# Hybrid layer with S5, HGRN and mLSTM branches and gated feed-forward

A Trainium2 kernel in Tile, and a series of changes to it. Each change is traced through the code, then its result is given.

The kernel works on 256 tokens of a 2048-wide residual and streams the large weight matrices through `run_jobs`. Each job is loaded by DMA into a `raw` tile, and `split` cuts its parts into a high and a low F32R tile, `wh` on ScalarE and `wl` on VectorE, with three slots per tag. TensorE multiplies them with the equally split activations into the PSUM banks `mp`, and the evacuations returned by each part are stepped one part later. Generators for the norms and the three branches are advanced by `pump` between the matmuls, steered by the modelled engine times in `Clock`. `manual_schedule` keeps the written order, and Tile adds the semaphores and the waits for slots.

## The inputs

The reference program's inputs, by name, type and shape:

~~~text
x: float32 [1, 256, 2048]
mix_norm: float32 [1, 2048]
w_in: float32 [1, 2048, 12040]
s5_lam_re: float32 [1, 32, 64]
s5_lam_im: float32 [1, 32, 64]
s5_log_dt: float32 [1, 32]
s5_b_re: float32 [1, 32, 64, 16]
s5_b_im: float32 [1, 32, 64, 16]
s5_c_re: float32 [1, 32, 16, 64]
s5_c_im: float32 [1, 32, 16, 64]
s5_d: float32 [1, 512]
s5_w_glu: float32 [1, 512, 512]
s5_b_glu: float32 [1, 512]
hg_lower_bounds: float32 [1, 768]
hg_norm: float32 [1, 768]
ml_conv_w: float32 [1, 4, 768]
ml_conv_b: float32 [1, 768]
ml_w_qk: float32 [1, 4, 192, 384]
ml_b_ig: float32 [1, 4]
ml_b_fg: float32 [1, 4]
ml_norm: float32 [1, 768]
w_branch: float32 [1, 2048, 2048]
w_out: float32 [1, 2048, 2048]
ffn_norm: float32 [1, 2048]
ffn_w_up: float32 [1, 2048, 11264]
ffn_conv_w: float32 [1, 3, 11264]
ffn_conv_b: float32 [1, 11264]
ffn_w_down: float32 [1, 5632, 2048]
final_norm: float32 [2048]
~~~

## The kernel

This version passes the check below. Parts that the changes do not touch are left out, as marked.

~~~python
import math
from contextlib import ExitStack
import numpy as np
import concourse.bass as bass
import concourse.tile as tile
from concourse import mybir
from concourse._compat import with_exitstack
F32 = mybir.dt.float32
F32R = mybir.dt.float32r
I32 = mybir.dt.int32
AF = mybir.ActivationFunctionType
ALU = mybir.AluOpType
MULT, ADD, SUB, MAX, MIN = ALU.mult, ALU.add, ALU.subtract, ALU.max, ALU.min
LN_EXP = "natural_log_exp_and_others"
TABLES = {AF.Ln: 1, AF.Exp: 1, AF.Sigmoid: 2, AF.Silu: 3, AF.Gelu_apprx_tanh: 4}
P = 128
T = 256
D = 2048
KT = D // P
NT = 2
EPS = 1e-6
S5W, HW, MW = 512, 768, 768
HEADS = 6
MH, MD = 4, 192
FF = 5632
FT = FF // P
RAW = 2112
COLS = {}
def _columns():
    at = 0
    for name, n in (("mix", KT), ("lre", 16), ("lim", 16), ("ldt", 16), ("ffn", KT), ("fin", KT),
                    ("s5d", 4), ("bglu", 4), ("lb", 6), ("hgn", 6), ("cw", 24), ("cb", 6), ("mln", 6),
                    ("fw", 3 * 2 * FT), ("fb", 2 * FT), ("gb", 2)):
        COLS[name] = (at, n)
        at += n
    return at
NCOL = _columns()
class Clock:
    def __init__(self):
        self.t = {"pe": 0.0, "act": 0.0, "dve": 0.0, "pool": 0.0}
        self.table = None
    def run(self, eng, after, cost):
        self.t[eng] = max(self.t[eng], after + 0.07) + cost
        return self.t[eng]
def width(ap):
    n = 1
    for s in ap.shape[1:]:
        n *= s
    return n
@with_exitstack
def hybrid_trunk(ctx: ExitStack, tc: tile.TileContext, a, dbg=None, stop=None):
    nc = tc.nc
    ctx.enter_context(tc.manual_schedule())
    pool = ctx.enter_context(tc.tile_pool(name="sb", bufs=1))
    psum = ctx.enter_context(tc.tile_pool(name="ps", bufs=1, space=bass.MemoryType.PSUM))
    ck = Clock()
    POWERS_AT, SCALED_AT = 34.0, 45.0
    ready = {}
    def sb(shape, dt, tag, bufs=1, name=None):
        return pool.tile(shape, dt, tag=tag, bufs=bufs, name=name or tag)
    def page(i, shape, dt=F32, name=None):
        return pool.tile(shape, dt, tag=f"pg{i}", bufs=1, name=name or f"pg{i}")
    def scratch(shape=(P, T), dt=F32, name="tk"):
        return pool.tile(list(shape), dt, tag="tk", bufs=8, name=name)
    def small(shape, name, dt=F32, bufs=1):
        return pool.tile(list(shape), dt, tag="sm_" + name, bufs=bufs, name=name)
    def main_ps():
        return psum.tile([P, 512], F32, tag="mp", bufs=4, name="mp")
    opened = []
    def ring():
        opened.append([psum.tile([P, 512], F32, tag="xp", bufs=4, name="xp"), False])
        return opened[-1][0]
    def side(n=1):
        while not all(opened[k - 4][1] for k in range(len(opened), len(opened) + n) if k >= 4):
            yield "wait"
        got = []
        for _ in range(n):
            got.append(ring())
        return got if n > 1 else got[0]
    def shut(*banks):
        for b in banks:
            for o in opened[-8:]:
                if o[0] is b:
                    o[1] = True
    def act(out, in_, func, after=0.0, **kw):
        nc.scalar.activation(out=out, in_=in_, func=func, **kw)
        table = TABLES.get(func)
        load = 1.28 if table not in (None, ck.table) else 0.0
        ck.table = table or ck.table
        return ck.run("act", after, 0.18 + 0.00086 * width(in_) + 0.1 * len(kw) + load)
    def cost(eng, n, per):
        return (0.2 if n <= 64 else 0.15 + per * n) if eng == "dve" else 0.35 if n <= 64 else 0.3 + 2 * per * n
    def tt(out, in0, in1, op, after=0.0, eng="dve"):
        e = nc.vector if eng == "dve" else nc.gpsimd
        e.tensor_tensor(out=out, in0=in0, in1=in1, op=op)
        return ck.run(eng, after, cost(eng, width(out), 0.00104))
    def ts(out, in0, s1, op0, s2=None, op1=None, after=0.0, eng="dve"):
        e = nc.vector if eng == "dve" else nc.gpsimd
        if op1 is None:
            e.tensor_scalar(out=out, in0=in0, scalar1=s1, scalar2=None, op0=op0)
        else:
            e.tensor_scalar(out=out, in0=in0, scalar1=s1, scalar2=s2, op0=op0, op1=op1)
        return ck.run(eng, after, cost(eng, width(out), 0.0008))
    def stt(out, in0, s, in1, op0, op1, after=0.0):
        nc.vector.scalar_tensor_tensor(out=out, in0=in0, scalar=s, in1=in1, op0=op0, op1=op1)
        return ck.run("dve", after, cost("dve", width(out), 0.00104))
    def scan(out, d0, d1, init, op0, op1, after=0.0):
        nc.vector.tensor_tensor_scan(out=out, data0=d0, data1=d1, initial=init, op0=op0, op1=op1)
        return ck.run("dve", after, 0.13 + 0.00215 * width(out))
    def mm(out, lhsT, rhs, start, stop, after=0.0):
        nc.tensor.matmul(out, lhsT, rhs, start=start, stop=stop)
        n = width(rhs)
        t = ck.t["pe"]
        cost = 0.004 + 0.000445 * n if lhsT.dtype == F32R else max(0.224, 0.00168 * n)
        if after <= t:
            after = t - 0.07
        return ck.run("pe", after, cost)
    def transpose(out, in_, ident, after=0.0):
        nc.tensor.transpose(out, in_, ident)
        return ck.run("pe", max(after, ck.t["pe"]) - 0.07, 0.11)
    def f32(ap):
        return ap.bitcast(F32)
    def bc(ap, shape):
        return ap.broadcast_to(shape)
    def rsqrt_steps(v, shape, tag, bufs=1):
        r, w = small(shape, tag + "_r", bufs=bufs), small(shape, tag + "_w", bufs=bufs)
        nc.scalar.preload_act_table_set(LN_EXP)
        t = act(w, v, AF.Ln)
        t = act(r, w, AF.Exp, scale=-0.5, after=t)
        yield from until("dve", t)
        stt(w, r, -0.5, r, MULT, MULT)
        tt(w, w, v, MULT)
        return r, stt(r, w, 1.5, r, ADD, MULT)
    cols = sb([P, NCOL], F32, "cols")
    ident = sb([P, P], F32, "ident")
    ones = sb([P, P], F32, "ones")
    eps = sb([P, 1], F32, "eps")
    def col(name, i=0, n=1):
        at, _ = COLS[name]
        return cols[:, at + i:at + i + n]
    HX = sb([P, 2, KT, T], F32R, "HX")
    HH, HL = HX[:, 0], HX[:, 1]
    R1 = sb([P, T], F32, "R1")
    ACC = sb([P, T], F32, "ACC")
    r1c = sb([P, NT], F32, "r1c")
    def half(i, name):
        return pool.tile([P, 8, T], F32, tag=f"m8{i}", bufs=1, name=name)
    jobs = []
    def add_job(src, ncol, subs, need=None, before=None):
        jobs.append(dict(src=src, ncol=ncol, subs=subs, need=need, before=before))
        return jobs[-1]
    def load(job, part=None):
        if "raw" not in job:
            job["raw"] = sb([P, RAW], F32, "raw", bufs=3)
        for i, (c0, n) in enumerate(job.get("pieces") or [(0, job["ncol"])]):
            if part is None or i == part:
                nc.sync.dma_start(out=job["raw"][:, c0:c0 + n], in_=job["src"][:, c0:c0 + n])
    def split(job, c0, n):
        raw = job["raw"]
        wh = sb([P, RAW // 2], F32R, "wh", bufs=3)
        wl = sb([P, RAW // 2], F32R, "wl", bufs=3)
        t = act(wh[:, :n], raw[:, c0:c0 + n], AF.Copy)
        t = tt(wl[:, :n], raw[:, c0:c0 + n], f32(wh[:, :n]), SUB, after=t)
        return wh, wl, t
    gens = []
    margin = [0.0]
# ... lines 167 to 184 left out
    def drain(name, key=None):
        def open_yet():
            return key not in ready if key else any(g[0] == name for g in gens)
        margin[0] = 0.0
        while open_yet():
            before = dict(ck.t)
            pump(upto=name)
            if before == ck.t and open_yet():
                late = max(ck.t.values())
                if min(ck.t.values()) < late:
                    ck.t = dict.fromkeys(ck.t, late)
                else:
                    raise RuntimeError(f"{name} waits for what never comes")
        margin[0] = MARGIN
    def until(eng, t):
        while ck.t[eng] < t + (margin[0] if eng == "pe" else 0.0):
            yield "wait"
    def wait_for(*names):
        while not all(n in ready for n in names):
            yield "wait"
        return max(ready[n] for n in names)
    LOAD, SPLIT, LEAD, MARGIN = 3, 2, 2.25, 0.6
    FIRST = (6.0, 8.5, 9.6, 10.4, 13.0, 15.5, 18.5, 21.0, 24.0, 26.5, 28.5, 31.0)
    def run_jobs():
        subs = [(j, k) for j, job in enumerate(jobs) for k in range(len(job["subs"]))]
        loaded = [2]
        parts = {}
        late = []
        def load_to(j):
            while loaded[0] <= min(j, len(jobs) - 1):
                load(jobs[loaded[0]])
                loaded[0] += 1
        def split_to(i):
            while len(parts) <= min(i, len(subs) - 1):
                j, k = subs[len(parts)]
                job = jobs[j]
                load_to(j)
                c0, n, _ = job["subs"][k]
                parts[len(parts)] = split(job, c0, n)
        def step_all(its):
            left = []
            for it in its:
                try:
                    next(it)
                    left.append(it)
                except StopIteration:
                    pass
            return left
        yield load_to, split_to
        load_to(LOAD - 1)
        split_to(SPLIT - 1)
        for i, (j, k) in enumerate(subs):
            job = jobs[j]
            if k == 0 and job["need"]:
                drain(*job["need"])
            if k == 0 and job["before"]:
                job["before"]()
            if job.get("flush") == k:
                while late:
                    late = step_all(late)
            for e in ("act", "dve"):
                ck.t[e] = max(ck.t[e], ck.t["pe"])
            split_to(i + SPLIT)
            load_to(j + LOAD - 1)
            wh, wl, t = parts[i]
            parts[i] = None
            ck.t["pe"] = max(ck.t["pe"], FIRST[i] if i < len(FIRST) else t)
            work = job["subs"][k][2](wh, wl)
            first, evac = True, None
            while evac is None:
                try:
                    next(work)
                except StopIteration as end:
                    evac = end.value or []
                if first:
                    late = step_all(late)
                    first = False
                pump()
            late += [f() for f in evac]
        while late:
            late = step_all(late)
    def form_a(src, moving, evac, nk=KT, need=None, before=None, flush=False, early=False, wide=False):
        st = {}
        def finish():
            yield from evac(st["ps"].rearrange("p (x t) -> p x t", x=2) if wide else st["ps"][:, :T])
            if early:
                shut(st["ps"])
        def sub(k0, n, first, last):
            def fn(wh, wl):
                if first:
                    st["ps"] = ring() if early else main_ps()
                ps = st["ps"][:, :T]
                both = st["ps"].rearrange("p (x t) -> p x t", x=2)
                for k in range(n):
                    if k == n // 2:
                        yield
                    w_h, w_l = wh[:, k * P:(k + 1) * P], wl[:, k * P:(k + 1) * P]
                    b, e = first and k == 0, last and k == n - 1
                    x = moving(k0 + k)
                    if not wide:
                        mm(ps, w_h, x[:, 0], b, False)
                        mm(ps, w_h, x[:, 1], False, False)
                        mm(ps, w_l, x[:, 0], False, e)
                    elif e:
                        mm(ps, w_l, x[:, 0], False, False)
                        mm(both, w_h, x, False, True)
                    else:
                        mm(both, w_h, x, b, False)
                        mm(ps, w_l, x[:, 0], False, False)
                if last:
                    return [finish]
            return fn
        at = 0
        for c0 in range(0, nk, 16):
            m = min(16, nk - c0)
            subs = []
            for s0 in range(0, m, 8):
                n = min(8, m - s0)
                subs.append((s0 * P, n * P, sub(c0 + s0, n, c0 + s0 == 0, c0 + s0 + n == nk)))
            job = add_job(src[:, at:at + m * P], m * P, subs, need if c0 == 0 else None, before if c0 == 0 else None)
            if flush and c0 + m == nk:
                job["flush"] = len(subs) - 1
            at += m * P
    def form_b(src2, evac, n=T, need=None):
        st = {}
        def sub(k0, first, last):
            def fn(wh, wl):
                if first:
                    st["ps"] = [main_ps(), main_ps()]
                for k in range(4):
                    if k == 2:
                        yield
                    w_h, w_l = wh[:, k * n:(k + 1) * n], wl[:, k * n:(k + 1) * n]
                    b, e = first and k == 0, last and k == 3
                    for i in range(NT):
                        hi, lo = HH[:, k0 + k, i * P:(i + 1) * P], HL[:, k0 + k, i * P:(i + 1) * P]
                        ps = st["ps"][i][:, :n]
                        mm(ps, hi, w_h, b, False)
                        mm(ps, hi, w_l, False, False)
                        mm(ps, lo, w_h, False, e)
                if last:
                    return [lambda i=i: evac(st["ps"][i][:, :n], i) for i in range(NT)]
            return fn
        for c in range(2):
            add_job(src2[c], 8 * n, [(s * 4 * n, 4 * n, sub(8 * c + 4 * s, c + s == 0, c + s == 2)) for s in range(2)],
                    need=need if c == 0 else None)
    def first_products(w, evacs):
        st = {}
        def sub(g, ms):
            def fn(wh, wl):
                if g == 0:
                    for m in ms:
                        st[m] = main_ps()
                for j, m in enumerate(ms):
                    if j:
                        yield
                    ps = st[m][:, :T]
                    for i, (x, k) in enumerate([(x, k) for x in (0, 2, 1) for k in range(4)]):
                        c = (j * 4 + k) * P
                        mm(ps, (wl if x == 2 else wh)[:, c:c + P], HX[:, x % 2, 4 * g + k, :], g == 0 and i == 0,
                           g == 3 and i == 11)
                yield
                if g == 3:
                    return [lambda m=m: evacs[m](st[m][:, :T]) for m in ms]
            return fn
        for g in range(4):
            per = 1 if g == 0 else 2
            job = add_job(w[g], 2048, [(m * 512, per * 512, sub(g, range(m, m + per))) for m in range(0, 4, per)])
            job["pieces"] = [(c, n) for c, n, _ in job["subs"]]
    def h_parts(k):
        return HX[:, :, k, :]
    def pairs(x):
        return x.rearrange("p (t x) -> p x t", x=2)
    def total(out, ps):
        t = act(out, ps[:, 1], AF.Copy, after=ck.t["pe"] - 2.6)
        return tt(out, ps[:, 0], out, ADD, after=t)
    v = {}
    def project():
        w = a["w_in"]
        n = 0
        def evac_u(m):
            def f(ps):
                yield from wait_for("r1")
                if m == 0:
                    v["u"] = page(7, [P, 4, T], name="u")
                ready[f"u{m}"] = tt(v["u"][:, m, :].rearrange("p (x t) -> p x t", x=2), pairs(ps), pairs(R1), MULT,
                                    after=ck.t["pe"] - 2.6)
            return f
        def evac_act(key, pg, m, count, func):
            def f(ps):
                yield from wait_for("r1")
                if m == 0:
                    v[key] = page(pg, [P, count, T], name=key)
                x = scratch(name="pr")
                tt(x, ps, R1, MULT, after=ck.t["pe"] - 2.6)
                yield
                ready[f"{key}{m}"] = act(v[key][:, m, :], x, func)
            return f
        def evac_tok(key, pg, c, func):
            def f(ps, i):
                yield from wait_for("r1")
                if c == 0 and i == 0:
                    v[key] = page(pg, [P, NT, HW], name=key)
                ready[f"{key}{c}{i}"] = act(v[key][:, i, c * T:(c + 1) * T], ps, func, scale=r1c[:, i:i + 1],
                                            after=ck.t["pe"] - 2.6)
            return f
        def evac_cx(m):
            def f(ps):
                yield from wait_for("r1")
                if m == 0:
                    v["cx"] = page(4, [P, 6, T + 3], name="cx")
                    nc.vector.memset(v["cx"][:, :, 0:3], 0.0)
                ready[f"cx{m}"] = tt(v["cx"][:, m, 3:], ps, R1, MULT, after=ck.t["pe"] - 2.6)
            return f
        def evac_v(c):
            def f(ps, i):
                yield from wait_for("r1")
                if c == 0 and i == 0:
                    v["v"] = page(5, [P, NT, MH, MD + 1], name="v")
                    nc.vector.memset(v["v"][:, :, :, MD:MD + 1], 1.0)
                    v["gif"] = small([P, NT, 8], "gif")
                if c == 0:
                    ready[f"gif{i}"] = act(v["gif"][:, i, :], ps[:, T:T + 8], AF.Copy, scale=r1c[:, i:i + 1])
                at = c * T
                while at < (c + 1) * T:
                    h, o = divmod(at, MD)
                    m = min(MD - o, (c + 1) * T - at)
                    ready[f"v{c}{i}"] = act(v["v"][:, i, h, o:o + m], ps[:, at - c * T:at - c * T + m], AF.Copy,
                                            scale=r1c[:, i:i + 1], after=ck.t["pe"] - 2.6)
                    at += m
            return f
        first_products(w, [evac_u(m) for m in range(4)])
        n += 4
        for m in range(6):
            form_a(w[n], h_parts, evac_act("f", 0, m, 6, AF.Sigmoid), early=m < 2); n += 1
        jobs[6]["need"], jobs[6]["flush"] = ["r1"], 0
        for m in range(6):
            form_a(w[n], h_parts, evac_act("q", 1, m, 6, AF.Silu)); n += 1
        for c in range(3):
            form_b([w[n], w[n + 1]], evac_tok("V", 2, c, AF.Copy)); n += 2
        for m in range(6):
            form_a(w[n], h_parts, evac_cx(m)); n += 1
        form_b([a["w_vg"][0], a["w_vg"][1]], evac_v(0), T + 8)
        for c in range(1, 3):
            form_b([w[n], w[n + 1]], evac_v(c)); n += 2
        tail = n
        n += 12
        return n, tail, evac_tok
    def project_tail(n, evac_tok):
        w = a["w_in"]
        for key, pg, func in (("og", 3, AF.Silu), ("o", 6, AF.Sigmoid)):
            for c in range(3):
                form_b([w[n], w[n + 1]], evac_tok(key, pg, c, func), need=["hg", "hgl"] if c == 0 and key == "og" else None)
                n += 2
    def t16(name, dt=F32):
        return small([P, 16], "s5_" + name, dt)
    def s5_modulus():
        lre, lim = col("lre", 0, 16), col("lim", 0, 16)
        den, dw = t16("den"), t16("dw")
        tt(den, lre, lre, MULT)
        tt(dw, lim, lim, MULT)
        tt(den, den, dw, ADD)
        nc.vector.reciprocal(out=dw, in_=den)
        tt(den, den, dw, MULT)
        ts(den, den, -1.0, MULT, 2.0, ADD)
        tden = tt(den, den, dw, MULT)
        v["den"] = (den, tden)
    def s5_parameters():
# ... lines 453 to 466 left out
        def gt(*k, **kw):
            return tt(*k, eng="pool", **kw)
        def gs(*k, **kw):
            return ts(*k, eng="pool", **kw)
        def over(x, n):
            return bc(x.unsqueeze(1), [P, n, 16])
        def less(r, x, n, parts, m):
            z = small([P, 4, 16], "s5_z")
            gt(z[:, :m], over(n, m), parts, MULT)
            for i in range(m):
                gt(r, x if i == 0 else r, z[:, i], SUB)
# ... lines 478 to 543 left out
        CB = page(13, [P, 1536], name="s5c")
        CM = page(15, [P, 1024 + P], name="s5ca")
        BA = page(11, [P, 1536], name="s5ba")
# ... lines 547 to 551 left out
    def s5():
# ... lines 553 to 555 left out
        H = T // 2
# ... lines 557 to 577 left out
        def times(out, x, s):
            sr, si = (bc(y.unsqueeze(1).unsqueeze(3), [P, 2, 16, 32]) for y in s)
            tt(z, x, si, MULT, after=SCALED_AT)
            yield
            tt(out, x, sr, MULT)
            yield
# ... lines 584 to 644 left out
        def emit_bu(q):
            yield from wait_for(f"u{q}")
            yield from stack(q)
            us, as_, bs, t = stacked[q]
            yield from until("pe", t)
            banks = yield from side(2)
            out = [b.rearrange("p (b t) -> p b t", b=4) for b in banks]
            for r in range(2):
                for b in range(4):
                    mm(out[r][:, b, :], as_[:, r, b, :], us[:, b, :H], True, False)
                    mm(out[r][:, b, :], bs[:, r, b, :], us[:, b, H:], False, True)
            return banks, out
# ... lines 657 to 668 left out
        def skip():
            bank, yps, q, t = v.pop("ypre")
            yield from until("dve", t)
            yield stt(yg[:, q, :], yg[:, q, :], col("s5d", q), yps, MULT, ADD)
            shut(bank)
# ... lines 674 to 739 left out
    def hgrn():
# ... lines 741 to 771 left out
        SC = page(10, [P, 12, P], name="sc")
        EB = [page(p, [P, 2, 6 * P], name="hge") for p in (11, 3)]
        KB = [page(p, [P, 12, P], name="kp") for p in (12, 6)]
        SXM = page(13, [P, 6 * P + 7 * 64], name="sx")
        SX = SXM[:, :6 * P].rearrange("p (h t) -> p h t", t=P)
# ... lines 777 to 792 left out
        def halves(x, B):
            return x.rearrange("p (n r b) -> p n r b", r=2, b=B)
        for lev in range(8):
            B = 1 << lev
            n = N6 // (2 * B)
            E, KP = EB[lev % 2], KB[lev % 2]
# ... lines 799 to 914 left out
    def ml_conv():
        for m in range(6):
            yield from wait_for(f"cx{m}")
            cx = v["cx"]
            cv = scratch(name="cv")
            t = act(cv, cx[:, m, 3:], AF.Identity, scale=col("cw", 4 * m + 3), bias=col("cb", m), after=ready[f"cx{m}"])
            yield from until("dve", t)
            for j in range(3):
                t = stt(cv, cx[:, m, j:j + T], col("cw", 4 * m + j), cv, MULT, ADD)
            yield from until("act", t)
            ready[f"ca{m}"] = act(cx[:, m, 3:], cv, AF.Silu)
            yield
    def ml_gates():
# ... lines 928 to 962 left out
        A = ig
# ... lines 964 to 1043 left out
    def ml_end():
        yield from wait_for(*[f"ml{h}" for h in range(MH)])
        yield from to_channels(v["yct"], "mln", 2, 3, "yc")
        ready["yc"] = ck.t["dve"]
    merged = {}
    def gate_tile(src, m, key, at=None, wide=False):
        def evac(ps):
            if at is None:
                s = scratch(name="gate")
            else:
                if key == "a" and m == 4:
                    yield from wait_for("us2")
                if (m - 4 if key == "a" else m) % 6 == 0:
                    merged["page", m // 6] = page(at[m // 6], [P, 6, T], name="gates")
                s = merged["page", 0 if key == "a" else m // 6][:, m % 6, :]
            merged[key, m] = s
            if wide:
                total(s, ps)
                tt(s, s, R1, MULT)
            else:
                tt(s, ps, R1, MULT, after=ck.t["pe"] - 2.6)
            yield
            act(s, s, AF.Sigmoid)
        form_a(src, h_parts, evac, wide=wide)
    def branch_job(src, ms, nk, key, need):
        subs = []
        per = max(1, 8 // nk)
        for s0 in range(0, len(ms), per):
            group = ms[s0:s0 + per]
            def fn(wh, wl, group=group):
                yh, yl = v["y" + key + "h"], v["y" + key + "l"]
                out = []
                yield
                for j, m in enumerate(group):
                    ps = main_ps()[:, :T]
                    for k in range(nk):
                        c = (j * nk + k) * P
                        mm(ps, wh[:, c:c + P], yh[:, k, :], k == 0, False)
                        mm(ps, wh[:, c:c + P], yl[:, k, :], False, False)
                        mm(ps, wl[:, c:c + P], yh[:, k, :], False, k == nk - 1)
                    out.append(lambda ps=ps, m=m: evac(ps, m))
                return out
            subs.append((s0 * nk * P, len(group) * nk * P, fn))
        def evac(ps, m):
            s = merged.pop((key, m))
            if key == "a":
                if m % 8 == 0:
                    merged["t", m // 8] = half(m // 8, "merged")
                ready[f"ba{m}"] = tt(merged["t", m // 8][:, m % 8, :], ps, s, MULT, after=ck.t["pe"] - 2.6)
                return
            dst = merged["t", m // 8][:, m % 8, :]
            tt(s, ps, s, MULT, after=ck.t["pe"] - 2.6)
            t = tt(dst, dst, s, ADD)
            yield
            if key == "c":
                if m == 0:
                    v["m"] = [page(p, [P, 2, 3, T], F32R, name="m") for p in (7, 10, 11, 12, 13, 14)]
                x = m_parts(m)
                t = act(x[:, 0], dst, AF.Copy, after=t)
                yield
                tt(x[:, 1], dst, f32(x[:, 0]), SUB, after=t)
        add_job(src, len(ms) * nk * P, subs, need=need)
    def m_parts(k):
        return v["m"][k // 3][:, :, k % 3, :]
    def squares(x, m):
        sq = scratch(name="sq")
        t = act(sq, x, AF.Square)
        if m == 0:
            nc.gpsimd.tensor_copy(out=ACC, in_=sq)
            ck.run("pool", t, 0.3)
        elif m < KT - 1:
            tt(ACC, ACC, sq, ADD, eng="pool", after=t)
        return sq
    def row_stats(terms):
        bank = yield from side()
        ps = bank[:, :T]
        for i, x in enumerate(terms):
            mm(ps, ones, x, i == 0, i == len(terms) - 1)
        yield
        r, var, w = scratch(name="rs"), scratch(name="var"), scratch(name="rw")
        t = act(w, ps, AF.Ln, scale=1.0 / D, bias=eps[:, 0:1], after=ck.t["pe"])
        ts(var, ps, 1.0 / D, MULT, EPS, ADD, after=ck.t["pe"])
        shut(bank)
        t = act(r, w, AF.Exp, scale=-0.5, after=t)
        yield
        stt(w, r, -0.5, r, MULT, MULT, after=t)
        tt(w, w, var, MULT)
        stt(R1, w, 1.5, r, ADD, MULT)
    def table_for_ln():
        nc.scalar.preload_act_table_set(LN_EXP)
    def w_out_tiles():
        def before():
            v["x"] = []
            for i in range(2):
                v["x"].append(half(i, "x2"))
                nc.gpsimd.dma_start(out=v["x"][i], in_=a["x"][:, 8 * i:8 * i + 8, :])
            ready.pop("r1")
        def evac(m):
            def f(ps):
                x = v["x"][m // 8][:, m % 8, :]
                t = tt(x, x, ps[:, 0], ADD, after=ck.t["pe"] - 2.6)
                t = tt(x, x, ps[:, 1], ADD)
                yield
                act(HH[:, m, :], x, AF.Copy, scale=col("ffn", m))
                sq = squares(x, m)
                yield
                stt(HL[:, m, :], x, col("ffn", m), f32(HH[:, m, :]), MULT, SUB)
                if m == KT - 1:
                    def stats(t=ck.t["act"]):
                        yield from until("pe", t)
                        yield from row_stats([ACC, sq])
                        ready["r2"] = ck.t["dve"]
                    gens.append(("r1", stats()))
            return f
        for m in range(KT):
            form_a(a["w_out"][m], m_parts, evac(m), before=before if m == 0 else table_for_ln if m == 8 else None, flush=m == 0,
                   wide=True)
    gp = {}
    def ffn_up():
        def conv(ps, ch, keep):
            yield from wait_for("r2")
            up, y = scratch(name="up"), scratch(name="upc")
            total(up, ps)
            tt(up, up, R1, MULT)
            yield
            act(y, up, AF.Identity, scale=col("fw", 3 * ch + 2), bias=col("fb", ch))
            yield
            stt(y[:, 1:], up[:, :T - 1], col("fw", 3 * ch + 1), y[:, 1:], MULT, ADD)
            stt(y[:, 2:], up[:, :T - 2], col("fw", 3 * ch), y[:, 2:], MULT, ADD)
            yield
            keep["y"] = y
        def evac_a(j):
            def f(ps):
                k = {}
                yield from conv(ps, j, k)
                act(k["y"], k["y"], AF.Silu)
                gp["a", j] = k["y"]
            return f
        def evac_b(j):
            def f(ps):
                k = {}
                yield from conv(ps, FT + j, k)
                y = k["y"]
                if j % 3 == 0:
                    gp[j // 3] = page(j // 3, [P, 2, 3, T], F32R, name="g")
                tt(y, y, gp.pop(("a", j)), MULT)
                yield
                x = g_parts(j)
                act(x[:, 0], y, AF.Copy)
                yield
                tt(x[:, 1], y, f32(x[:, 0]), SUB)
            return f
        for j in range(FT):
            form_a(a["w_up"][2 * j], h_parts, evac_a(j), flush=j == 0, wide=True)
            form_a(a["w_up"][2 * j + 1], h_parts, evac_b(j), wide=True)
    def g_parts(k):
        return gp[k // 3][:, :, k % 3, :]
    def w_down_tiles():
        def evac(m):
            def f(ps):
                x = v["x"][m // 8][:, m % 8, :]
                if m < KT - 1:
                    tt(x, x, ps[:, 0], ADD, after=ck.t["pe"] - 2.6)
                    tt(x, x, ps[:, 1], ADD)
                else:
                    tt(x, x, ps, ADD, after=ck.t["pe"])
                if m < KT - 1:
                    yield
                sq = squares(x, m)
                if m < KT - 1:
                    yield
                    act(x, x, AF.Copy, scale=col("fin", m))
                else:
                    yield from row_stats([ACC, sq])
            return f
        for m in range(KT):
            form_a(a["w_down"][m], g_parts, evac(m), nk=FT, before=table_for_ln if m == 8 else None, flush=m == 0,
                   wide=m < KT - 1)
    def finish():
        at = 0
        for g, n in enumerate((1, 2, 3, 4, 4, 2)):
            i, o = divmod(at, 8)
            while n:
                m = min(n, 8 - o)
                x = v["x"][i][:, o:o + m, :]
                if at + m == KT:
                    if m > 1:
                        tt(x[:, :m - 1, :], x[:, :m - 1, :], bc(R1.unsqueeze(1), [P, m - 1, T]), MULT)
                    stt(x[:, m - 1, :], x[:, m - 1, :], col("fin", KT - 1), R1, MULT, MULT)
                else:
                    tt(x, x, bc(R1.unsqueeze(1), [P, m, T]), MULT)
                (nc.sync, nc.scalar)[g % 2].dma_start(out=a["out"][:, at:at + m, :], in_=x)
                at, n = at + m, n - m
                i, o = divmod(at, 8)
    def first_norm(load_to, split_to):
        xs = [half(i, "xT") for i in range(2)]
        def piece(p):
            return xs[p // 2][:, 4 * (p % 2):4 * (p % 2) + 4, :]
        nc.gpsimd.memset(ones, 1.0)
        nc.gpsimd.memset(eps, EPS)
        params = s5_parameters()
        next(params)
        nc.sync.dma_start(out=cols[:, :4 * KT], in_=a["cols"][:, :4 * KT])
        load(jobs[0], 0)
        for p in range(4):
            (nc.sync if p else nc.scalar).dma_start(out=piece(p), in_=a["x"][:, 4 * p:4 * p + 4, :])
            if p == 0:
                table_for_ln()
                for i in range(1, 4):
                    load(jobs[0], i)
            elif p == 1:
                load(jobs[1])
            else:
                load_to(p)
        for _ in range(8):
            mm(main_ps()[:, :T], ones, bc(ones[:, 0:1], [P, T]), True, True)
        next(params)
        sums = []
        def square(p):
            sq = page(p, [P, 4, T], name="sq0")
            act(sq, piece(p), AF.Square)
            tt(sq[:, 0:2], sq[:, 0:2], sq[:, 2:4], ADD)
            tt(sq[:, 0], sq[:, 0], sq[:, 1], ADD)
            sums.append(sq[:, 0])
        split_to(0)
        done = 0
        for p in range(4):
            for m in range(4 * p, 4 * p + 4):
                x = xs[m // 8][:, m % 8, :]
                if m % 4 == 0:
                    ts(HH[:, m, :], x, col("mix", m), MULT)
                else:
                    act(HH[:, m, :], x, AF.Copy, scale=col("mix", m))
                if m in (11, 15):
                    y = scratch(name="xm")
                    ts(y, x, col("mix", m), MULT, eng="pool")
                    tt(HL[:, m, :], y, f32(HH[:, m, :]), SUB, eng="pool")
                else:
                    stt(HL[:, m, :], x, col("mix", m), f32(HH[:, m, :]), MULT, SUB)
            for _ in jobs[p]["subs"]:
                split_to(done)
                done += 1
                if done == 8:
                    square(0)
            if p == 0:
                nc.scalar.dma_start(out=cols[:, 4 * KT:], in_=a["cols"][:, 4 * KT:])
                nc.scalar.dma_start(out=ident, in_=a["ident"])
        split_to(done)
        square(1)
        split_to(done + 1)
        square(2)
        square(3)
        s5_modulus()
        for _ in params:
            pass
        ck.t = {"pe": 6.0, "act": 31.0, "dve": 33.0, "pool": 45.0}
        return sums
    def first_stats(sums):
        yield from until("pe", ck.t["dve"])
        yield from row_stats(sums)
        yield from until("pe", ck.t["dve"])
        bank = yield from side()
        ps = bank[:, :T]
        for i in range(NT):
            transpose(ps[:, i * P:(i + 1) * P], R1[:, i * P:(i + 1) * P], ident)
        yield from until("act", ck.t["pe"])
        ready["r1"] = act(r1c, ps.rearrange("p (i t) -> p i t", i=NT)[:, :, 0], AF.Copy)
        shut(bank)
    def begin(name, g):
        def whole():
            yield from g()
            ready[name + "done"] = max(ck.t.values())
        gens.append((name, whole()))
    n, rest, evac_tok = project()
    def gate_pair(key, base, ms, src, nk, need):
        for m in ms:
            gate_tile(a["w_in"][base + m], m, key, wide=key != "a")
        branch_job(src, ms, nk, key, need)
    for m in range(8):
        gate_tile(a["w_in"][n + m], m, "a", (3, 3) if m >= 4 else None)
    for g in range(2):
        branch_job(a["w_ba"][g], list(range(4 * g, 4 * g + 4)), 4, "a", ["s5"] if g == 0 else None)
# ... lines 1326 to 1350 left out
    for h in range(MH):
        begin("ml", lambda h=h: ml_head(h))
    begin("ml", ml_end)
    for _ in main:
        pass
    finish()
_NAMES = ("x", "cols", "ident", "hmask", "cmask", "sel", "s5b", "s5bl", "s5c", "w_in", "w_vg", "w_glu", "w_qk",
          "w_ba", "w_bb", "w_bc", "w_out", "w_up", "w_down")
def _layouts(i):
    f = np.float32
    def stationary(w):
        k, m = w.shape
        return w.reshape(k // P, P, m // P, P).transpose(2, 1, 0, 3).reshape(m // P, P, k)
    def streamed(w):
        _, n = w.shape
        return w.reshape(2, 8, P, n // T, T).transpose(3, 0, 2, 1, 4).reshape(2 * (n // T), P, 2048)
    def column(x):
        return np.asarray(x).reshape(-1, P).T
    o = {}
    o["x"] = np.asarray(i["x"])[0].T.reshape(KT, P, T).transpose(1, 0, 2)
    w = np.asarray(i["w_in"])[0]
    at = np.cumsum([0, S5W, HW, HW, HW, HW, MW, MW, MW, MH, MH])
    u, q, fg, iv, og, cx, mv, mo, ig, fo = (w[:, at[n]:at[n + 1]] for n in range(10))
    o["w_in"] = np.concatenate([stationary(u), stationary(fg), stationary(q), streamed(iv), stationary(cx),
                                streamed(mv[:, T:]), streamed(og), streamed(mo), stationary(w[:, at[10]:])])
    o["w_in"][:4] = o["w_in"][:4].reshape(4, P, 4, 512).transpose(2, 1, 0, 3).reshape(4, P, D)
    vg = np.concatenate([mv[:, :T], ig, fo], axis=1)
    o["w_vg"] = vg.reshape(2, 8, P, T + 8).transpose(0, 2, 1, 3).reshape(2, P, 8 * (T + 8))
    o["w_glu"] = np.asarray(i["s5_w_glu"])[0].reshape(4, P, 4, P).transpose(1, 2, 0, 3).reshape(P, 2048)
    wb = np.asarray(i["w_branch"])[0]
    def branch(w, per):
        k = w.shape[0] // P
        return w.reshape(k, P, KT // per, per, P).transpose(2, 1, 3, 0, 4).reshape(KT // per, P, per * k * P)
    o["w_ba"], o["w_bb"], o["w_bc"] = branch(wb[:S5W], 4), branch(wb[S5W:S5W + HW], 2), branch(wb[S5W + HW:], 2)
    o["w_out"] = stationary(np.asarray(i["w_out"])[0])
    up = stationary(np.asarray(i["ffn_w_up"])[0])
    o["w_up"] = up.reshape(2, FT, P, D).transpose(1, 0, 2, 3).reshape(2 * FT, P, D)
    o["w_down"] = stationary(np.asarray(i["ffn_w_down"])[0])
    qk = np.asarray(i["ml_w_qk"])[0]
    qk = np.concatenate([qk[..., :MD], qk[..., MD + P:], qk[..., MD:MD + P]], axis=-1)
    wq = np.zeros((MH, 2, P, 2 * MD), f)
    for h in range(MH):
        at = 64 * (h % 2)
        wq[h].reshape(2 * P, 2 * MD)[at:at + MD] = qk[h]
    o["w_qk"] = wq.reshape(2, 4, P, 2 * MD).transpose(0, 2, 1, 3)
    b = np.zeros((3, 32, 4, 2, 4, P), f)
    c, bl = np.zeros((P, 2, 16, 32), f), np.zeros((P, 2, 16, 32), f)
    for r, (bn, cn) in enumerate((("s5_b_re", "s5_c_re"), ("s5_b_im", "s5_c_im"))):
        bw, cw = np.asarray(i[bn])[0], np.asarray(i[cn])[0]
        for g in range(32):
# ... lines 1401 to 1431 left out
def kernel(**inputs):
    import concourse.bacc as _bacc
    from concourse.bass_utils import run_bass_kernel_spmd as _run
    arrays = _layouts(inputs)
    nc = _bacc.Bacc("TRN2", target_bir_lowering=False, num_devices=1, dynamic_dma_scratch_size=4096)
    aps = {n: nc.dram_tensor(n, x.shape, mybir.dt.from_np(x.dtype), kind="ExternalInput").ap() for n, x in arrays.items()}
    aps["out"] = nc.dram_tensor("out_0_dram", (P, KT, T), F32, kind="ExternalOutput").ap()
    with tile.TileContext(nc) as tc:
        hybrid_trunk(tc, aps)
    r = _run(nc, [arrays], core_ids=[0])
    got = r.results[0]["out_0_dram"]
    return np.ascontiguousarray(got.transpose(1, 0, 2).reshape(D, T).T)[None]
~~~

## The check

Each version is built for the chip and then run in the instruction-level simulator with its race detector on. The run must end, and the outputs must be finite and agree with the reference within bounds. A version can fail by a data race (a PSUM bank conflict among them), a semaphore race, a deadlock, NaN or inf, wrong values, a read of memory that it has not written, or a refusal by the build. The simulator fills memory that was never written with NaN and refuses most reads of bytes that still belong to an earlier tile. Tile gives a tile its slot at its first write; tiles of one tag take their slots in the order in which the code first writes them, while other ready work may be reordered; a deadlock over slots is found when the kernel is built.

## Change 1, to the kernel above

~~~diff
--- before.py
+++ after.py
@@ -204,9 +204,10 @@
             yield "wait"
         return max(ready[n] for n in names)
     LOAD, SPLIT, LEAD, MARGIN = 3, 2, 2.25, 0.6
-    FIRST = (6.0, 8.5, 9.6, 10.4, 13.0, 15.5, 18.5, 21.0, 24.0, 26.5, 28.5, 31.0)
+    FIRST = (9.5, 13.0, 19.1, 20.4, 23.8)
     def run_jobs():
         subs = [(j, k) for j, job in enumerate(jobs) for k in range(len(job["subs"]))]
+        subs[1], subs[2] = subs[2], subs[1]
         loaded = [2]
         parts = {}
         late = []
@@ -413,11 +414,13 @@
                                             scale=r1c[:, i:i + 1], after=ck.t["pe"] - 2.6)
                     at += m
             return f
-        first_products(w, [evac_u(m) for m in range(4)])
-        n += 4
+        for m in range(4):
+            form_a(w[n], h_parts, evac_u(m)); n += 1
+        for job in jobs[:2]:
+            job["pieces"] = [(0, 1024), (1024, 1024)]
         for m in range(6):
             form_a(w[n], h_parts, evac_act("f", 0, m, 6, AF.Sigmoid), early=m < 2); n += 1
-        jobs[6]["need"], jobs[6]["flush"] = ["r1"], 0
+        jobs[5]["need"] = ["r1"]
         for m in range(6):
             form_a(w[n], h_parts, evac_act("q", 1, m, 6, AF.Silu)); n += 1
         for c in range(3):
@@ -1221,20 +1224,16 @@
                    wide=m < KT - 1)
     def finish():
         at = 0
-        for g, n in enumerate((1, 2, 3, 4, 4, 2)):
+        for g, n in enumerate((1, 2, 2, 3, 4, 4)):
             i, o = divmod(at, 8)
-            while n:
-                m = min(n, 8 - o)
-                x = v["x"][i][:, o:o + m, :]
-                if at + m == KT:
-                    if m > 1:
-                        tt(x[:, :m - 1, :], x[:, :m - 1, :], bc(R1.unsqueeze(1), [P, m - 1, T]), MULT)
-                    stt(x[:, m - 1, :], x[:, m - 1, :], col("fin", KT - 1), R1, MULT, MULT)
-                else:
-                    tt(x, x, bc(R1.unsqueeze(1), [P, m, T]), MULT)
-                (nc.sync, nc.scalar)[g % 2].dma_start(out=a["out"][:, at:at + m, :], in_=x)
-                at, n = at + m, n - m
-                i, o = divmod(at, 8)
+            x = v["x"][i][:, o:o + n, :]
+            if at + n == KT:
+                tt(x[:, :n - 1, :], x[:, :n - 1, :], bc(R1.unsqueeze(1), [P, n - 1, T]), MULT, eng="pool")
+                stt(x[:, n - 1, :], x[:, n - 1, :], col("fin", KT - 1), R1, MULT, MULT)
+            else:
+                tt(x, x, bc(R1.unsqueeze(1), [P, n, T]), MULT)
+            (nc.sync, nc.scalar)[g % 2].dma_start(out=a["out"][:, at:at + n, :], in_=x)
+            at += n
     def first_norm(load_to, split_to):
         xs = [half(i, "xT") for i in range(2)]
         def piece(p):
@@ -1243,30 +1242,21 @@
         nc.gpsimd.memset(eps, EPS)
         params = s5_parameters()
         next(params)
-        nc.sync.dma_start(out=cols[:, :4 * KT], in_=a["cols"][:, :4 * KT])
-        load(jobs[0], 0)
+        nc.scalar.dma_start(out=cols[:, :4 * KT], in_=a["cols"][:, :4 * KT])
+        table_for_ln()
         for p in range(4):
-            (nc.sync if p else nc.scalar).dma_start(out=piece(p), in_=a["x"][:, 4 * p:4 * p + 4, :])
-            if p == 0:
-                table_for_ln()
-                for i in range(1, 4):
-                    load(jobs[0], i)
-            elif p == 1:
-                load(jobs[1])
-            else:
-                load_to(p)
+            nc.sync.dma_start(out=piece(p), in_=a["x"][:, 4 * p:4 * p + 4, :])
+            if p < 2:
+                load(jobs[p], 0)
+        load(jobs[0], 1)
+        load(jobs[1], 1)
+        nc.scalar.dma_start(out=cols[:, 4 * KT:], in_=a["cols"][:, 4 * KT:])
+        nc.scalar.dma_start(out=ident, in_=a["ident"])
+        load_to(2)
         for _ in range(8):
             mm(main_ps()[:, :T], ones, bc(ones[:, 0:1], [P, T]), True, True)
+        s5_modulus()
         next(params)
-        sums = []
-        def square(p):
-            sq = page(p, [P, 4, T], name="sq0")
-            act(sq, piece(p), AF.Square)
-            tt(sq[:, 0:2], sq[:, 0:2], sq[:, 2:4], ADD)
-            tt(sq[:, 0], sq[:, 0], sq[:, 1], ADD)
-            sums.append(sq[:, 0])
-        split_to(0)
-        done = 0
         for p in range(4):
             for m in range(4 * p, 4 * p + 4):
                 x = xs[m // 8][:, m % 8, :]
@@ -1280,23 +1270,22 @@
                     tt(HL[:, m, :], y, f32(HH[:, m, :]), SUB, eng="pool")
                 else:
                     stt(HL[:, m, :], x, col("mix", m), f32(HH[:, m, :]), MULT, SUB)
-            for _ in jobs[p]["subs"]:
-                split_to(done)
-                done += 1
-                if done == 8:
-                    square(0)
-            if p == 0:
-                nc.scalar.dma_start(out=cols[:, 4 * KT:], in_=a["cols"][:, 4 * KT:])
-                nc.scalar.dma_start(out=ident, in_=a["ident"])
-        split_to(done)
-        square(1)
-        split_to(done + 1)
-        square(2)
-        square(3)
-        s5_modulus()
+            if p < 2:
+                split_to(p)
+        split_to(3)
+        load_to(3)
         for _ in params:
             pass
-        ck.t = {"pe": 6.0, "act": 31.0, "dve": 33.0, "pool": 45.0}
+        sums = []
+        for p in range(4):
+            sq = page(p, [P, 4, T], name="sq0")
+            act(sq, piece(p), AF.Square)
+            tt(sq[:, 0:2], sq[:, 0:2], sq[:, 2:4], ADD)
+            tt(sq[:, 0], sq[:, 0], sq[:, 1], ADD)
+            sums.append(sq[:, 0])
+            if p == 1:
+                split_to(4)
+        ck.t = {"pe": 9.7, "act": 22.8, "dve": 25.9, "pool": 45.0}
         return sums
     def first_stats(sums):
         yield from until("pe", ck.t["dve"])
@@ -1373,7 +1362,6 @@
     u, q, fg, iv, og, cx, mv, mo, ig, fo = (w[:, at[n]:at[n + 1]] for n in range(10))
     o["w_in"] = np.concatenate([stationary(u), stationary(fg), stationary(q), streamed(iv), stationary(cx),
                                 streamed(mv[:, T:]), streamed(og), streamed(mo), stationary(w[:, at[10]:])])
-    o["w_in"][:4] = o["w_in"][:4].reshape(4, P, 4, 512).transpose(2, 1, 0, 3).reshape(4, P, D)
     vg = np.concatenate([mv[:, :T], ig, fo], axis=1)
     o["w_vg"] = vg.reshape(2, 8, P, T + 8).transpose(0, 2, 1, 3).reshape(2, P, 8 * (T + 8))
     o["w_glu"] = np.asarray(i["s5_w_glu"])[0].reshape(4, P, 4, P).transpose(1, 2, 0, 3).reshape(P, 2048)
~~~

The change computes the u tiles with `form_a` instead of `first_products`, interleaves the first two tiles, drops the host permutation of `w_in`, and reworks `first_norm` and `finish`. Two things are to be checked: whether `split_to` in `first_norm` reuses `wh`, `wl` and `raw` slots without a circular wait, and whether the u banks are evacuated before a fifth `mp` tile is written, with `need` on `jobs[5]`.

`wh`, `wl` and `raw` have three slots each, and the swapped parts 0 to 4 are (0,0), (1,0), (0,1), (1,1), (2,0). Split 3 reuses part 0's slot, whose matmuls read `HX` tiles 0 to 7, written at p = 0 and 1. `load_to(3)` reuses job 0's `raw`, read by splits 0 and 2, which have fresh slots. Split 4, ahead of the last two squares, reuses part 1's slot. With 24 matmuls of 0.118 per part, parts 0 to 3 end at 12.5, 15.8, 21.9 and 24.8. `first_stats` waits for at least 25.9, so `row_stats` stands behind parts 0 and 1 and no circle forms.

The u tiles take the four `mp` banks, and jobs 4 and 5 are `early` and take `xp`. `jobs[5]["need"]` makes sure that `r1` is drained before job 5; by job 5's first `step_all(late)` at the latest, all four `evac_u` have gone through their one `tt`. Job 6 opens the fifth `mp` tile afterwards. Unpermuted, column `k * P` of `w_in[m]` is input tile k of output tile m, as `form_a` reads it. The `finish` groups start at 0, 1, 3, 5, 8 and 12, none crossing 8.

Verdict: it passes the check.

Result: the version passed the check.

## Change 2, on top of change 1

~~~diff
--- before.py
+++ after.py
@@ -329,29 +329,6 @@
         for c in range(2):
             add_job(src2[c], 8 * n, [(s * 4 * n, 4 * n, sub(8 * c + 4 * s, c + s == 0, c + s == 2)) for s in range(2)],
                     need=need if c == 0 else None)
-    def first_products(w, evacs):
-        st = {}
-        def sub(g, ms):
-            def fn(wh, wl):
-                if g == 0:
-                    for m in ms:
-                        st[m] = main_ps()
-                for j, m in enumerate(ms):
-                    if j:
-                        yield
-                    ps = st[m][:, :T]
-                    for i, (x, k) in enumerate([(x, k) for x in (0, 2, 1) for k in range(4)]):
-                        c = (j * 4 + k) * P
-                        mm(ps, (wl if x == 2 else wh)[:, c:c + P], HX[:, x % 2, 4 * g + k, :], g == 0 and i == 0,
-                           g == 3 and i == 11)
-                yield
-                if g == 3:
-                    return [lambda m=m: evacs[m](st[m][:, :T]) for m in ms]
-            return fn
-        for g in range(4):
-            per = 1 if g == 0 else 2
-            job = add_job(w[g], 2048, [(m * 512, per * 512, sub(g, range(m, m + per))) for m in range(0, 4, per)])
-            job["pieces"] = [(c, n) for c, n, _ in job["subs"]]
     def h_parts(k):
         return HX[:, :, k, :]
     def pairs(x):
@@ -1224,16 +1201,20 @@
                    wide=m < KT - 1)
     def finish():
         at = 0
-        for g, n in enumerate((1, 2, 2, 3, 4, 4)):
+        for g, n in enumerate((1, 2, 3, 4, 4, 2)):
             i, o = divmod(at, 8)
-            x = v["x"][i][:, o:o + n, :]
-            if at + n == KT:
-                tt(x[:, :n - 1, :], x[:, :n - 1, :], bc(R1.unsqueeze(1), [P, n - 1, T]), MULT, eng="pool")
-                stt(x[:, n - 1, :], x[:, n - 1, :], col("fin", KT - 1), R1, MULT, MULT)
-            else:
-                tt(x, x, bc(R1.unsqueeze(1), [P, n, T]), MULT)
-            (nc.sync, nc.scalar)[g % 2].dma_start(out=a["out"][:, at:at + n, :], in_=x)
-            at += n
+            while n:
+                m = min(n, 8 - o)
+                x = v["x"][i][:, o:o + m, :]
+                if at + m == KT:
+                    if m > 1:
+                        tt(x[:, :m - 1, :], x[:, :m - 1, :], bc(R1.unsqueeze(1), [P, m - 1, T]), MULT)
+                    stt(x[:, m - 1, :], x[:, m - 1, :], col("fin", KT - 1), R1, MULT, MULT)
+                else:
+                    tt(x, x, bc(R1.unsqueeze(1), [P, m, T]), MULT)
+                (nc.sync, nc.scalar)[g % 2].dma_start(out=a["out"][:, at:at + m, :], in_=x)
+                at, n = at + m, n - m
+                i, o = divmod(at, 8)
     def first_norm(load_to, split_to):
         xs = [half(i, "xT") for i in range(2)]
         def piece(p):
~~~

The change deletes the function `first_products` and gives `finish` output groups that may be cut at the boundary between the two `x2` halves, with the last products on VectorE. Two things are to be checked: whether no remaining code calls `first_products`, and whether the inner loop of `finish` scales and stores each of the `KT` tiles exactly once with the right half and offset.

In the version it starts from, `project` fills `jobs[0]` to `jobs[3]` with `form_a(w[n], h_parts, evac_u(m))` for m = 0 to 3. `first_products` acted only when called, by its own `add_job`, and no printed line calls it. Deleting it removes no job, tile or index, and `jobs[5]["need"]` still names the second f tile.

`finish` walks (1, 2, 3, 4, 4, 2), which sums to 16. The pieces are tile 0, tiles 1-2, 3-5, then the group at 6: `min(4, 8 - 6)` gives 6-7, the inner loop sets `at` to 8 and recomputes `i, o` as 1, 0, and 8-9 follows. Then come 10-13 and 14-15. Each piece lies in one half, and each tile is scaled and stored once.

`w_down_tiles` multiplied tiles 0 to 14 by `col("fin", m)` but not tile 15. Only `at + m == KT`, at 14 + 2, takes the `stt` with `col("fin", KT - 1)`; tile 14 gets the plain `tt`. Each store reads what its piece wrote, so Tile makes it wait for that write.

Verdict: it passes the check.

Result: the version passed the check.

## Change 3, to the kernel above

~~~diff
--- before.py
+++ after.py
@@ -1221,20 +1221,16 @@
                    wide=m < KT - 1)
     def finish():
         at = 0
-        for g, n in enumerate((1, 2, 3, 4, 4, 2)):
+        for g, n in enumerate((1, 2, 2, 3, 4, 4)):
             i, o = divmod(at, 8)
-            while n:
-                m = min(n, 8 - o)
-                x = v["x"][i][:, o:o + m, :]
-                if at + m == KT:
-                    if m > 1:
-                        tt(x[:, :m - 1, :], x[:, :m - 1, :], bc(R1.unsqueeze(1), [P, m - 1, T]), MULT)
-                    stt(x[:, m - 1, :], x[:, m - 1, :], col("fin", KT - 1), R1, MULT, MULT)
-                else:
-                    tt(x, x, bc(R1.unsqueeze(1), [P, m, T]), MULT)
-                (nc.sync, nc.scalar)[g % 2].dma_start(out=a["out"][:, at:at + m, :], in_=x)
-                at, n = at + m, n - m
-                i, o = divmod(at, 8)
+            x = v["x"][i][:, o:o + n, :]
+            if at + n == KT:
+                tt(x[:, :n - 1, :], x[:, :n - 1, :], bc(R1.unsqueeze(1), [P, n - 1, T]), MULT, eng="pool")
+                stt(x[:, n - 1, :], x[:, n - 1, :], col("fin", KT - 1), R1, MULT, MULT)
+            else:
+                tt(x, x, bc(R1.unsqueeze(1), [P, n, T]), MULT)
+            (nc.sync, nc.scalar)[g % 2].dma_start(out=a["out"][:, at:at + n, :], in_=x)
+            at += n
     def first_norm(load_to, split_to):
         xs = [half(i, "xT") for i in range(2)]
         def piece(p):
~~~

The change regroups the output tiles in `finish`, drops the loop that cuts a group at the half boundary, and puts most of the last group's multiply on GpSimd. Two things are to be checked: whether the groups cover all `KT` tiles with none crossing from `v["x"][0]` into `v["x"][1]`, and whether the last store waits for both the GpSimd and the VectorE writes.

The sizes (1, 2, 2, 3, 4, 4) sum to 16, and `at` takes the values 0, 1, 3, 5, 8 and 12. `divmod(at, 8)` then gives half 0 with the slices 0:1, 1:3, 3:5 and 5:8, and half 1 with 0:4 and 4:8. The fourth group ends exactly at tile 7, so a single slice of `v["x"][i]` holds each group and no cut is needed. Only at = 12 meets `at + n == KT`, so tile 15 alone takes the `stt` with `col("fin", KT - 1)`, the factor that `w_down_tiles` left out for m = 15.

In that group GpSimd's `tt` writes `x[:, :3, :]`, tiles 12 to 14, and VectorE's `stt` writes `x[:, 3, :]`. Both read `R1`, which the last `stt` of `row_stats` wrote on VectorE. All operands are in SBUF, which GpSimd can reach. The two writes are disjoint, and the store reads `x[:, 0:4, :]`. Tile records a dependency on each writer and puts a wait for both semaphores before the DMA, so the order between the two engines is immaterial.

Verdict: it passes the check.

Result: the version passed the check.

## Change 4, on top of change 3

~~~diff
--- before.py
+++ after.py
@@ -1369,7 +1369,6 @@
     u, q, fg, iv, og, cx, mv, mo, ig, fo = (w[:, at[n]:at[n + 1]] for n in range(10))
     o["w_in"] = np.concatenate([stationary(u), stationary(fg), stationary(q), streamed(iv), stationary(cx),
                                 streamed(mv[:, T:]), streamed(og), streamed(mo), stationary(w[:, at[10]:])])
-    o["w_in"][:4] = o["w_in"][:4].reshape(4, P, 4, 512).transpose(2, 1, 0, 3).reshape(4, P, D)
     vg = np.concatenate([mv[:, :T], ig, fo], axis=1)
     o["w_vg"] = vg.reshape(2, 8, P, T + 8).transpose(0, 2, 1, 3).reshape(2, P, 8 * (T + 8))
     o["w_glu"] = np.asarray(i["s5_w_glu"])[0].reshape(4, P, 4, P).transpose(1, 2, 0, 3).reshape(P, 2048)
~~~

The change removes the host-side line in `_layouts` that rearranges the first four blocks of `w_in`. Two things are to be checked: whether each 512-column piece of `w[g]` holds the weights of output tile `m` for the `HX` tiles `4 * g + k` that `first_products` multiplies it with, and whether the later `w_in` blocks keep the order that `project` indexes.

`stationary(u)` lays block g out so that column `t * P + c` holds the weight from input tile t to output tile g. `first_products` passes `w[g]` to `add_job` and cuts it at `m * 512`. Inside a part it reads `c = (j * 4 + k) * P`, which is column `(4 * m + k) * P` of the block, multiplies it with `HX[:, x % 2, 4 * g + k, :]` and accumulates in `st[m]`. Without the rearrangement that column is input tile 4m + k for output tile g.

For g = 0, m = 1, k = 0 the matmul takes the weight of input tile 4 and output tile 0, multiplies it with tile 0 of the activations and adds it to u tile 1. The indices agree only where m equals g, in 4 of the 16 blocks. All shapes stay equal, so nothing is refused, and the sums are finite.

The removed line touched `[:4]` only, and `project` reads the other projections from n = 4 on, so those keep their order. `evac_u` scales the mixed sums by `R1` into `v["u"]`, which feeds the S5 branch, and the outputs disagree with the reference.

Verdict: it gives wrong values.

Result: the version gave wrong values.

~~~text
output 0 (1, 256, 2048): relative error 5.107e-02 (under 2e-2 is asked for); farthest at (0, 177, 975): -8.171393394470215 for -6.200373649597168
~~~

## Change 5, on top of change 2

~~~diff
--- before.py
+++ after.py
@@ -1201,20 +1201,16 @@
                    wide=m < KT - 1)
     def finish():
         at = 0
-        for g, n in enumerate((1, 2, 3, 4, 4, 2)):
+        for g, n in enumerate((1, 2, 2, 3, 4, 4)):
             i, o = divmod(at, 8)
-            while n:
-                m = min(n, 8 - o)
-                x = v["x"][i][:, o:o + m, :]
-                if at + m == KT:
-                    if m > 1:
-                        tt(x[:, :m - 1, :], x[:, :m - 1, :], bc(R1.unsqueeze(1), [P, m - 1, T]), MULT)
-                    stt(x[:, m - 1, :], x[:, m - 1, :], col("fin", KT - 1), R1, MULT, MULT)
-                else:
-                    tt(x, x, bc(R1.unsqueeze(1), [P, m, T]), MULT)
-                (nc.sync, nc.scalar)[g % 2].dma_start(out=a["out"][:, at:at + m, :], in_=x)
-                at, n = at + m, n - m
-                i, o = divmod(at, 8)
+            x = v["x"][i][:, o:o + n, :]
+            if at + n == KT:
+                tt(x[:, :n - 1, :], x[:, :n - 1, :], bc(R1.unsqueeze(1), [P, n - 1, T]), MULT, eng="pool")
+                stt(x[:, n - 1, :], x[:, n - 1, :], col("fin", KT - 1), R1, MULT, MULT)
+            else:
+                tt(x, x, bc(R1.unsqueeze(1), [P, n, T]), MULT)
+            (nc.sync, nc.scalar)[g % 2].dma_start(out=a["out"][:, at:at + n, :], in_=x)
+            at += n
     def first_norm(load_to, split_to):
         xs = [half(i, "xT") for i in range(2)]
         def piece(p):
@@ -1343,6 +1339,7 @@
     u, q, fg, iv, og, cx, mv, mo, ig, fo = (w[:, at[n]:at[n + 1]] for n in range(10))
     o["w_in"] = np.concatenate([stationary(u), stationary(fg), stationary(q), streamed(iv), stationary(cx),
                                 streamed(mv[:, T:]), streamed(og), streamed(mo), stationary(w[:, at[10]:])])
+    o["w_in"][:4] = o["w_in"][:4].reshape(4, P, 4, 512).transpose(2, 1, 0, 3).reshape(4, P, D)
     vg = np.concatenate([mv[:, :T], ig, fo], axis=1)
     o["w_vg"] = vg.reshape(2, 8, P, T + 8).transpose(0, 2, 1, 3).reshape(2, P, 8 * (T + 8))
     o["w_glu"] = np.asarray(i["s5_w_glu"])[0].reshape(4, P, 4, P).transpose(1, 2, 0, 3).reshape(P, 2048)
~~~

The change regroups `finish`, with part of its last multiply on GpSimd, and adds a host-side rearrangement of the first four blocks of `w_in`. Two things are to be checked: whether no `finish` group crosses the halves of `v["x"]`, and whether each 128-column block of `w_in[m]` that `form_a` reads for a u tile holds the weights of output tile `m` and input tile `k`.

The `finish` groups start at 0, 1, 3, 5, 8 and 12, with slices 0:1, 1:3, 3:5 and 5:8 in half 0 and 0:4 and 4:8 in half 1. None crosses, tile 15 alone takes the `fin` product, and the last store reads what GpSimd and VectorE wrote, so Tile makes it wait for both. This place holds.

`stationary(u)` gives `w_in[m]` the weight of input tile t and output tile m at column `t * P`. The added line reshapes to (m, P, 4, 512) and swaps the block index with the 512-column group. Column `t * P` of block m then holds input tile 4m + t % 4 for output tile t // 4. `project` computes u with `form_a`, which multiplies the block at `(k0 + k) * P` with `h_parts(k0 + k)` into the bank of tile m.

For m = 0 and t = 4 the matmul pairs activation tile 4 with the weight of input tile 0 and output tile 1. Only t // 4 = m fits, 4 of 16 blocks per tile. Shapes agree and sums stay finite, so `v["u"]`, and through the S5 branch the output, is wrong.

Verdict: it gives wrong values.

Result: the version gave wrong values.

~~~text
output 0 (1, 256, 2048): relative error 5.107e-02 (under 2e-2 is asked for); farthest at (0, 177, 975): -8.171394348144531 for -6.200373649597168
~~~
